# A change to a kernel

A Trainium2 kernel in raw Bass. Each change is traced through the code before it is run; then its result is given, and at the end why.

## The inputs

From the reference program:

~~~python
D_MODEL = 1024
BATCH = 1
SEQ = 256
DEPTH = 1
N_META = 16
BLOCK_Q = 128
EPS = 1e-6
MLA_HEADS = 8
MLA_Q_RANK = 256
MLA_KV_RANK = 256
MLA_NOPE_DIM = 64
MLA_ROPE_DIM = 32
MLA_V_DIM = 64
MLA_QK_DIM = MLA_NOPE_DIM + MLA_ROPE_DIM
ROPE_THETA = 10000.0
DIFF_HEADS = 4
DIFF_HEAD_DIM = 64
DIFF_V_DIM = 2 * DIFF_HEAD_DIM
DIFF_QK_WIDTH = DIFF_HEADS * 2 * DIFF_HEAD_DIM
DIFF_V_WIDTH = DIFF_HEADS * DIFF_V_DIM
NUM_BUCKETS = 32
MAX_DISTANCE = 128
_S1 = MLA_Q_RANK
_S2 = _S1 + MLA_KV_RANK
_S3 = _S2 + MLA_ROPE_DIM
_S4 = _S3 + DIFF_QK_WIDTH
_S5 = _S4 + DIFF_QK_WIDTH
IN_WIDTH = _S5 + DIFF_V_WIDTH
IN_SPLITS = (_S1, _S2, _S3, _S4, _S5)
MIX_WIDTH = MLA_HEADS * MLA_V_DIM + DIFF_V_WIDTH
PEER_HEADS = 8
PEER_N_KEYS = 128
PEER_N_EXPERTS = PEER_N_KEYS * PEER_N_KEYS
PEER_TOPK = 16
PEER_QUERY_DIM = 256
PEER_SUBKEY_DIM = PEER_QUERY_DIM // 2
PEER_CHUNK = 128
MEM_LEN = 256
HEAD_DIM = 64
CONV_CH = D_MODEL // 4
MOBA_WIDTH = D_MODEL // 2
GLA_WIDTH = D_MODEL // 4
def setup_inputs(seed=0):
    out = dict(first_inputs(seed))
    for name, value in second_inputs(seed + 1).items():
        if name != "x":
            out[name + "_2"] = value
    return out
def setup_inputs(seed=0):
    import zlib
    import numpy as np
    out = dict(_drawn_inputs(seed))
    spreads = {}
    factors = {'mla_q_norm': 5.27,
     'mla_kv_norm': 4.521,
     'mla_qk_norm_q': 5.222,
     'mla_qk_norm_k': 5.171,
     'sc_conv_b_2': 6.914,
     'gla_b_gate_2': 8.0,
     'gla_norm_g_2': 4.787,
     'norm_xattn_g_2': 8.0,
     'norm_mem_g_2': 8.0,
     'ffn_conv_b_2': 27.752,
     'norm_ffn_g_2': 8.0}
    for name, (base, spread) in spreads.items():
        noise = np.random.default_rng([zlib.crc32(name.encode()), seed]).standard_normal(out[name].shape)
        drawn = base * np.exp(spread * noise) if base else spread * noise
        out[name] = __import__('jax').numpy.asarray(drawn.astype(out[name].dtype))
    for name, factor in factors.items():
        out[name] = (out[name] * factor).astype(out[name].dtype)
    return out
~~~

## The kernel

This version passes the check below. Parts that the changes do not touch are left out, as marked.

~~~python
from contextlib import ExitStack
import math
import numpy as np
import concourse.bass as bass
from concourse import mybir
F32 = mybir.dt.float32
F32R = mybir.dt.float32r
BF16 = mybir.dt.bfloat16
U32 = mybir.dt.uint32
ALU = mybir.AluOpType
ACT = mybir.ActivationFunctionType
AX = mybir.AxisListType
P = 128
D = 1024
KT = D // P
NQ = 256
# ... lines 17 to 28 left out
PH, NKEYS, TOPK = 8, 128, 16
EARLY = 100
SOFT_AT = 5
EARLY_G = NQ // 4
MH, GH, GDK, GDV, CHUNK = 8, 4, 32, 64, 64
# ... lines 34 to 41 left out
B_EARLY = B_QUERY + 4 * PH
B_BESIDE = B_QUERY + 2 * PH + EARLY - EARLY_G
B_V = B_QUERY + 2 * PH + EARLY
B_PEER = B_V + EARLY
B_IN2 = B_PEER + 2 * (NKEYS - EARLY)
B_OUT2 = B_IN2 + 25
B_FILL = B_OUT2 - 8
B_XQ = B_OUT2 + KT
B_XO = B_XQ + 2
B_FFN = B_XO + 2
# ... lines 52 to 58 stand in the diff
                  ("xattn", 8), ("mem", 8), ("ffn2", 8), ("cw", 6 * FT), ("cb", 2 * FT), ("final", 8)):
    PARAMS[_name] = (sum(n for _, n in PARAMS.values()), _n)
N_PARAMS = sum(n for _, n in PARAMS.values())
CONSTS = {}
# ... lines 63 to 81 left out
class At:
    def __init__(self, first, i=0, stride=0):
        self.first, self.i, self.stride = first, i, stride
    def plus(self, k):
        return At(self.first + k, self.i, self.stride)
    def mod(self, m):
        assert self.stride % m == 0
        return self.first % m
    def div(self, m):
        assert self.stride % m == 0
        return self.value(self.first // m, self.stride // m)
    def value(self, first=None, stride=None):
        first = self.first if first is None else first
        stride = self.stride if stride is None else stride
        return first + self.i * stride if stride else first
def build(nc, dram):
    ctx = ExitStack()
    with ctx:
# ... lines 100 to 102 left out
        def sem(name):
            if name not in sems:
                sems[name] = ctx.enter_context(nc.semaphore(name))
            return sems[name]
# ... lines 107 to 110 left out
        res = sb("res", [P, KT, NQ])
# ... lines 112 to 114 left out
        eps = sb("eps", [P, 8])
# ... lines 116 to 128 left out
        ps = ctx.enter_context(nc.psum_tensor("ps", [P, 8, 512], F32))
# ... lines 130 to 140 left out
        xf = area(KT * NK)
        rt = area(NK)
        rb = area(NK)
# ... lines 144 to 220 left out
        proj2 = area(25, NQ)
        conv_u = area(2, NQ)
        conv_y = area(2, NQ)
# ... lines 224 to 261 left out
        def pcol(name, k=0, rows=P):
            return par[0:rows, PARAMS[name][0] + k:PARAMS[name][0] + k + 1]
# ... lines 264 to 274 left out
        def flat2(a):
            return a.rearrange("p a b -> p (a b)")
        def banks(a, n):
            return ps[:, a:a + n, :].rearrange("p a b -> p (a b)")
# ... lines 279 to 286 left out
        M_PEER = M_QUERY + 2 * PH + EARLY
        M_IN2 = M_PEER
        M_OUT2 = M_IN2 + 25
        M_XQ = M_OUT2 + KT
        M_XO = M_XQ + 2
        M_FFN = M_XO + 2
        R_ATTN, R_MEM, R_PEER, R_MIX, R_XATTN, R_FFN, R_FINAL = range(7)
        DEFERRED = (R_MIX, R_XATTN, R_FFN)
        def normed(r):
            return KT * sum(i not in DEFERRED for i in range(r))
# ... lines 297 to 366 left out
        def _(sp):
# ... lines 368 to 371 left out
            def next_load(n):
                if B_MEM <= n.first - RING < B_OUT:
                    sp.wait_ge(sem("block_used"), n.first - RING + 1)
                else:
                    sp.wait_ge(*rest_taken(n.plus(-RING)))
# ... lines 377 to 379 left out
            def store(c, m):
                if c.first < UNDIVIDED // 2 and not c.stride:
                    sp.wait_ge(sem("undivided_gelu"), c.first + 1)
                else:
                    sp.wait_ge(sem("bank_free"), m.value())
# ... lines 385 to 387 left out
            sp.wait_ge(sem("h_loaded1"), 16)
            for j in range(1, RING):
                load(At(j))
            sp.dma_start(rel_in, dram["rel_bias"]).then_inc(sem("cst_loaded"), 16)
            sp.dma_start(cst, dram["consts"][:, N_CONSTS_KEPT:]).then_inc(sem("cst_loaded"), 16)
            sp.dma_start(kept[:, :], dram["consts"][:, 0:N_CONSTS_KEPT]).then_inc(sem("kept_loaded"), 16)
            for n in range(RING, B_EARLY + LOADS_AHEAD):
                next_load(At(n))
                if n == RING:
                    sp.dma_start(flat2(w_uq), dram["w_uq"]).then_inc(sem("wu_loaded"), 16)
                if n == RING + 1:
                    sp.dma_start(flat2(w_ukv), dram["w_ukv"]).then_inc(sem("wu_loaded"), 16)
                if n == RING + 2:
                    sp.dma_start(flat2(mem_t[:, :, :]), dram["mem_t"]).then_inc(sem("mem_loaded"), 16)
                if n == RING + 5:
                    sp.wait_ge(sem("line_stored"), 16)
                    sp.dma_start(scratch[:, 0:P], scratch[:, P:P + 1].to_broadcast([DH, P, LINE])).then_inc(sem("line_stored"), 16)
                if RING + 8 <= n < RING + 8 + DH:
                    h = n - RING - 8
                    sp.wait_ge(sem("line_stored"), 32)
                    for t in range(2):
                        start = FAR - N_META - P * t
                        src = skewed[h, start:start + P * (LINE - 1)].rearrange("(p j) -> p j", j=LINE - 1)[:, 0:NK]
                        sp.dma_start(bias[:, h, t, :], src).then_inc(sem("bias_loaded"), 16)
# ... lines 412 to 430 left out
            for j in range(RING):
                sp.wait_ge(sem(f"early_stored{j}"), 16 * (EARLY // RING - 1))
            sp.wait_ge(sem("g_ready"), NQ // 4)
# ... lines 434 to 439 left out
            with sp.Fori(0, EARLY // RING - 2) as i:
                for j in range(RING):
                    next_load(At(B_V + RING + LOADS_AHEAD + j, i, RING))
                    sp.wait_ge(sem("act_used"), At(RING + j + 1, i, RING).value())
# ... lines 444 to 447 left out
            left = N_BLOCKS - begin
            with sp.Fori(0, left // RING) as i:
                for j in range(RING):
# ... lines 451 to 456 stand in the diff
                pool.wait_ge(sem("hi_done"), n.value(taken(n.first)))
                s = n.mod(RING)
                for half in (slice(0, D // 2), slice(D // 2, D)):
                    ins = pool.tensor_tensor(w_lo[:, s, half], raw[:, s, half], w_hi[:, s, half].bitcast(F32), ALU.subtract)
                ins.then_inc(sem("lo_pool"), 1)
            def los(a, b):
                for n in range(a, b):
                    if lo_owner(n) == "pool":
                        lo(At(n))
            def norm_lo(r, T):
                for k in range(1, KT, 2):
                    pool.wait_ge(sem("rms_hi"), KT * (operands(r) - 1) + k + 1)
                    pool.tensor_tensor(x_k(1, k, T), xf[:, k * T:(k + 1) * T], x_k(0, k, T).bitcast(F32), ALU.subtract
# ... lines 470 to 481 left out
            def normalise(a, b):
                for u in range(a, b):
# ... lines 484 to 487 left out
                    for t in range(2):
                        s = scores_sb[:, u % 3, t, 0:seen(u, t)]
                        ins = pool.tensor_tensor(s, s, row_inv[:, u % 3, t:t + 1].to_broadcast([P, seen(u, t)]), ALU.mult)
# ... lines 491 to 495 left out
            for c in range(2):
                at = slice(2 * c * NK, 2 * (c + 1) * NK)
                pool.wait_ge(sem(f"h_loaded{c}"), 16)
                pool.tensor_tensor(sq[:, at], flat2(h_t)[:, at], flat2(h_t)[:, at], ALU.mult).then_inc(sem("in_squares"), 1)
            pool.wait_ge(sem("in_squares"), 2)
            pool.tensor_tensor(sq[:, 0:2 * NK], sq[:, 0:2 * NK], sq[:, 2 * NK:4 * NK], ALU.add).then_inc(sem("in_squares"), 1)
# ... lines 502 to 509 left out
            pool.wait_ge(sem("block_used"), UNDIVIDED_IN)
            pool.memset(flat2(q_full), 0.0)
            pool.memset(flat2(k_full), 0.0).then_inc(sem("heads_zero"), 1)
            los(B_IN + 5, B_IN + 7)
            pool.wait_ge(sem("rms_squares"), KT * (R_MEM + 1))
            pool.tensor_tensor(sq[:, 0:4 * NQ], sq[:, 0:4 * NQ], sq[:, 4 * NQ:8 * NQ], ALU.add).then_inc(sem("in_squares"), 1)
            pool.wait_ge(sem("in_squares"), 4)
            pool.tensor_tensor(sq[:, 0:2 * NQ], sq[:, 0:2 * NQ], sq[:, 2 * NQ:4 * NQ], ALU.add).then_inc(sem("in_squares"), 1)
# ... lines 518 to 521 left out
            pool.tensor_tensor(
                bias, bias, con("mask", at=cst).rearrange("p (t k) -> p t k", t=2).unsqueeze(1).to_broadcast([P, DH, 2, NK]),
                ALU.add).then_inc(sem("bias_ready"), 1)
# ... lines 525 to 534 left out
            los(B_V, B_V + 2)
            def even(first, end):
# ... lines 537 to 541 left out
                los(first + RING * rounds, end)
            even(B_V + 2, B_IN2 + 2)
            even(B_IN2 + 2, B_FILL + 2)
            for i in range(MH):
# ... lines 546 to 551 stand in the diff
            los(B_XO, B_FFN)
            normalise(U_X, U_END)
            los(B_FFN, B_FFN + 2)
            for b in range(2):
                pool.wait_ge(sem("rms_squares"), KT * R_FFN + 4 * b + 4)
                pool.tensor_tensor(sq[:, 4 * b * NQ:(4 * b + 2) * NQ], sq[:, 4 * b * NQ:(4 * b + 2) * NQ],
                                   sq[:, (4 * b + 2) * NQ:(4 * b + 4) * NQ], ALU.add).then_inc(sem("squares_folded"), 1)
            even(B_FFN + 2, N_BLOCKS)
        @block.scalar
        def _(act):
            def hi(n):
                s = n.mod(RING)
                act.wait_ge(sem(f"raw_loaded{s}"), n.div(RING) * 16 + 16)
                if n.first >= RING:
                    act.wait_ge(sem("block_used"), n.plus(1 - RING).value())
                act.activation(w_hi[:, s, :], raw[:, s, :], ACT.Copy).then_inc(sem("hi_done"), 1)
            ahead = [0]
            def his(upto):
                while ahead[0] < min(upto, N_BLOCKS):
                    if lo_owner(ahead[0]):
                        hi(At(ahead[0]))
                    ahead[0] += 1
            def evacuate(n, m, dst, rows=P, T=NQ, scale=1.0):
                act.wait_ge(sem("block_used"), n + 1)
                act.activation(dst, ps[0:rows, m % 2, 0:T], ACT.Copy, scale=scale).then_inc(sem("bank_free"), 1)
            def squares(src, k, T, n=1):
                act.activation(sq[:, k * T:(k + n) * T], src, ACT.Square).then_inc(sem("rms_squares"), n)
# ... lines 579 to 583 left out
            def norm_hi(r, T, n, tiles=range(KT)):
                if n:
                    act.wait_ge(sem("block_used"), n)
                for k in tiles:
                    act.wait_ge(sem("rms_xf"), normed(r) + k + 1)
                    act.activation(x_k(0, k, T), xf[:, k * T:(k + 1) * T], ACT.Copy).then_inc(sem("rms_hi"), 1)
            def gained_hi(r, gain, tiles):
                for k in tiles:
                    act.activation(x_k(0, k, NQ), res[:, k, :], ACT.Copy, scale=pcol(gain, k)).then_inc(sem("rms_hi"), 1)
            for c in range(4):
                at = slice(2 * c * NK, 2 * (c + 1) * NK)
                act.dma_start(flat2(h_t)[:, at], dram["h_t"][:, at]).then_inc(sem(f"h_loaded{c}"), 16)
# ... lines 596 to 598 left out
            for c in range(4):
                act.wait_ge(sem(f"h_loaded{c}"), 16)
                for k in range(2 * c, 2 * c + 2):
                    act.activation(in_op[:, 0, k, :], h_t[:, k, :], ACT.Copy, scale=pcol("attn", k)).then_inc(sem("undivided_hi"), 1)
# ... lines 603 to 605 left out
            for c in range(2, 4):
                at = slice(2 * c * NK, 2 * (c + 1) * NK)
                act.activation(sq[:, at], flat2(h_t)[:, at], ACT.Square).then_inc(sem("rms_squares"), KT // 2)
# ... lines 609 to 614 left out
            def evacuate_in(j):
                his(B_IN + j + 3)
                act.wait_ge(sem("block_used"), B_IN + j + 1)
# ... lines 618 to 630 left out
                ins.then_inc(sem("bank_free"), 1)
            def lat_squares(w):
                src, n = ((proj[:, 0:2, N_META:NK], NQ), (proj[:, 2:4, :], NK))[w]
                act.wait_ge(sem("bank_free"), M_IN + 2 * w + 2)
# ... lines 635 to 705 left out
                    act.wait_ge(sem("block_used"), B_MEM + j + 1)
# ... lines 707 to 740 left out
                act.wait_ge(sem("mix_ready"), w + 1)
# ... lines 742 to 769 left out
                act.wait_ge(sem("bank_free"), M_OUT + j + 1)
# ... lines 771 to 782 left out
            act.activation(inverse_ps, rb[:, 0:NQ], ACT.Copy).then_inc(sem("inverse_out"), 1)
            for k in range(KT):
# ... lines 785 to 788 left out
                act.wait_ge(sem("rms_xf"), normed(R_PEER) + k + 1)
# ... lines 790 to 793 left out
                act.wait_ge(sem("bank_free"), M_QUERY + 2 * c + 2)
                act.activation(a_out[:, c, :], ge[:, c, :], ACT.Gelu).then_inc(sem("undivided_gelu"), 1)
            def early(c, m):
                act.wait_ge(sem("block_used"), m.plus(B_QUERY - M_QUERY + 1).value())
                if c.first >= RING:
                    act.wait_ge(sem(f"early_stored{c.mod(RING)}"), c.div(RING) * 16)
                act.activation(a_out[:, c.mod(RING), :], ps[:, m.mod(2), 0:NQ], ACT.Gelu).then_inc(sem("bank_free"), 1)
            act.wait_ge(sem("bank_free"), M_QUERY + UNDIVIDED)
# ... lines 802 to 829 left out
            def chunk(d):
                act.wait_ge(sem("block_used"), d.value(B_PEER + max(2 * d.first, 1), 2 * d.stride))
# ... lines 832 to 846 left out
            act.wait_ge(sem("block_used"), B_IN2 - 3)
# ... lines 848 to 852 left out
            act.dma_start(cst2, dram["consts"][:, N_CONSTS_KEPT:]).then_inc(sem("cst2_loaded"), 16)
            act.dma_start(w_gate, dram["w_gate"]).then_inc(sem("cst2_loaded"), 16)
            act.dma_start(flat2(kv_x), mem_store).then_inc(sem("kv_back"), 16)
            def residual_squares(r):
                for b in range(4):
                    act.wait_ge(sem("res_ready"), 4 * r + b + 1)
                    squares(flat2(res[:, 2 * b:2 * b + 2, :]), 2 * b, NQ, 2)
            his(B_IN2 + 2)
            act.wait_ge(sem("block_used"), B_IN2 - 2)
            for b in range(4):
                act.wait_ge(sem("res_ready"), b + 1)
# ... lines 864 to 870 stand in the diff
            act.activation(z2, z, ACT.Abs).then_inc(sem("gate_step"), 1)
            act.wait_ge(sem("gate_step"), 1)
            act.activation(z2, z2, ACT.Exp, scale=-1.0).then_inc(sem("gate_step"), 1)
            his(B_IN2 + 6)
            act.wait_ge(sem("gate_step"), 2)
            act.activation(z2, z2, ACT.Ln, bias=E_ONE).then_inc(sem("gate_ln"), 1)
            his(B_IN2 + 7)
# ... lines 878 to 880 left out
            for n in range(NCH):
                last = csum[:, CHUNK * n + CHUNK - 1:CHUNK * n + CHUNK]
# ... lines 883 to 887 left out
            act.wait_ge(sem("bank_free"), M_IN2 + 7)
            act.activation(flat2(silu_o), flat2(proj2[:, 22:24, :]), ACT.Silu).then_inc(sem("silu_ready"), 1)
            act.wait_ge(sem("gla_turned"), 1)
            act.activation(flat2(v_gla), banks(2, 2)[0:CHUNK, :], ACT.Copy).then_inc(sem("gla_v"), 1)
            act.activation(flat2(kend_t), ps[0:CHUNK, 4, :], ACT.Copy).then_inc(sem("gla_v"), 1)
# ... lines 893 to 903 left out
            for i, (s, p, o) in enumerate(walk(U_MOBA, U_X)):
                if s is not None and i >= 2:
                    soft(s)
                his(min(B_FILL + 4 + i, B_OUT2 + RING))
                if i == 3:
                    mix_hi(0, y_gla, 6)
                if i == 9:
                    mix_hi(1, conv_y, 0)
                if o is not None:
                    head_out(o)
                if p is not None:
# ... lines 915 to 921 stand in the diff
                squares(res[:, j, :], j, NQ)
            root(R_XATTN, NQ)
            act.activation(eps[:, 5:6], eps[:, 4:5], ACT.Exp)
            soft(U_X)
# ... lines 926 to 937 stand in the diff
                for half, buf in enumerate((conv_a, conv_g)):
                    act.wait_ge(sem("bank_free"), p.value(M_FFN + 2 * p.first + half + 1, 2 * p.stride))
                    if half == 0 and p.first >= 2:
# ... lines 941 to 943 left out
            def silu(p):
                act.wait_ge(sem("conv_done"), p.value(2 * p.first + 1, 2 * p.stride))
                act.activation(act_a[:, p.mod(2), :], conv_a[:, p.mod(2), :], ACT.Silu).then_inc(sem("silu_done"), 1)
            def tile(p):
                n = At(B_FFN + 3 * p.first + 3, p.i, 3 * p.stride)
# ... lines 949 to 963 left out
            his(N_BLOCKS)
            silu(At(FT - 2))
            pair = At(FT - 1)
            act.wait_ge(sem("bank_free"), M_FFN + 2 * (FT - 1) + 1)
# ... lines 968 to 971 left out
            act.activation(act_a[0:HALF, 1, :], conv_g[0:HALF, 1, :], ACT.Silu)
            act.activation(act_a[HALF:P, 1, :], conv_g[0:HALF, 1, :], ACT.Silu).then_inc(sem("silu_done"), 1)
            act.wait_ge(sem("silu_done"), FT)
            act.activation(conv_g[0:HALF, 1, :], conv_g[HALF:P, 1, :], ACT.Copy).then_inc(sem("silu_done"), 1)
# ... lines 976 to 986 stand in the diff
            def step(ins):
                steps[0] += 1
                ins.then_inc(sem("dve_step"), 1)
                dve.wait_ge(sem("dve_step"), steps[0])
# ... lines 991 to 996 left out
            def los(upto):
                while ahead[0] < min(upto, N_BLOCKS):
                    if lo_owner(ahead[0]) == "dve":
                        lo(At(ahead[0]))
                    ahead[0] += 1
            def norm(r, src, gain, T, operand=True, inverted=False):
                if not inverted:
                    inverse_root(r, T)
                def lower(k):
                    dve.wait_ge(sem("rms_hi"), KT * (operands(r) - 1) + k + 1)
                    dve.tensor_tensor(x_k(1, k, T), xf[:, k * T:(k + 1) * T], x_k(0, k, T).bitcast(F32), ALU.subtract
                                      ).then_inc(sem("x_even"), 1)
                for k in range(KT):
                    dve.scalar_tensor_tensor(out=xf[:, k * T:(k + 1) * T], in0=src[:, k, :], scalar=pcol(gain, k),
                                             in1=rb[:, 0:T], op0=ALU.mult, op1=ALU.mult).then_inc(sem("rms_xf"), 1)
                    if operand and k % 2:
                        lower(k - 1)
            def gained_lo(r, gain, tiles=range(KT)):
                for k in tiles:
                    dve.wait_ge(sem("rms_hi"), KT * (operands(r) - 1) + k + 1)
                    dve.scalar_tensor_tensor(out=x_k(1, k, NQ), in0=res[:, k, :], scalar=pcol(gain, k), in1=x_k(0, k, NQ).bitcast(F32),
                                             op0=ALU.mult, op1=ALU.subtract).then_inc(sem("x_odd" if k % 2 else "x_even"), 1)
            def inverse_root(r, T=NQ):
                dve.wait_ge(sem("rms_root"), r + 1)
                step(dve.reciprocal(rb[:, 0:T], rt[:, 0:T]))
# ... lines 1022 to 1034 left out
            dve.tensor_tensor(sq[:, 0:2 * NK], sq[:, 0:2 * NK], sq[:, 4 * NK:6 * NK], ALU.add).then_inc(sem("squares_folded"), 1)
# ... lines 1036 to 1047 left out
            def latent_norm(w):
# ... lines 1049 to 1052 left out
                for k in range(2):
                    ins = dve.scalar_tensor_tensor(out=dst[:, k, :], in0=src[:, k, :], scalar=pcol(gain, k), in1=r,
# ... lines 1055 to 1067 left out
            for k in range(KT):
                ins = dve.scalar_tensor_tensor(out=mem_t[:, k, :], in0=mem_t[:, k, :], scalar=pcol("mem", k), in1=mem_rb,
                                               op0=ALU.mult, op1=ALU.mult)
            ins.then_inc(sem("rms_xf"), KT)
            dve.wait_ge(sem("bank_free"), M_IN + 5)
# ... lines 1073 to 1116 left out
            def soft_in(u):
# ... lines 1118 to 1136 left out
                if x["kind"] == "diff":
                    if u == U_DIFF:
                        dve.wait_ge(sem("bias_ready"), 1)
                    for t in range(2):
                        ins = dve.scalar_tensor_tensor(out=s[t], in0=src[t], scalar=rq[:, 1, t, 2 * h + x["map"]:2 * h + x["map"] + 1],
                                                       in1=bias[:, h, t, 0:seen(u, t)], op0=ALU.mult, op1=ALU.add)
                elif x["kind"] == "moba":
                    rel = con("rel", at=cst2).rearrange("p (t k) -> p t k", t=2)
                    for t in range(2):
                        ins = dve.scalar_tensor_tensor(out=s[t], in0=rel[:, t, 0:seen(u, t)], scalar=2.0 ** (-8.0 * (h + 1) / MH),
# ... lines 1147 to 1164 left out
            def combine(u):
                dve.wait_ge(sem("row_inverse"), u + 1)
                dve.wait_ge(sem("probs_normed"), u)
                for t in range(2):
                    n = seen(u, t)
                    s = scores_sb[:, u % 3, t, 0:n]
                    ins = dve.scalar_tensor_tensor(out=s, in0=s, scalar=row_inv[:, u % 3, t:t + 1], in1=scores_sb[:, (u - 1) % 3, t, 0:n],
# ... lines 1172 to 1185 left out
                                  ALU.subtract).then_inc(sem("mix_lo"), 1)
# ... lines 1187 to 1232 left out
                dve.wait_ge(sem("block_used"), n + 1)
                dve.tensor_tensor(dst, ps[:, bank, 0:NQ], src, ALU.add).then_inc(sem("bank_free"), 1)
# ... lines 1235 to 1244 left out
                dve.wait_ge(sem("block_used"), B_QUERY + w + 1)
                dve.tensor_tensor(dst, ps[:, (M_QUERY + w) % 2, 0:NQ], rb[:, 0:NQ], ALU.mult).then_inc(sem("bank_free"), 1)
# ... lines 1247 to 1259 left out
                                         op0=ALU.mult, op1=ALU.mult).then_inc(sem("rms_xf"), 1)
# ... lines 1261 to 1280 left out
            for j in range(2 * PH):
# ... lines 1282 to 1284 left out
                if j % 2:
                    h = j // 2
                    dve.wait_ge(sem("key_scores_read"), j + 1)
                    for t in range(2):
                        ins = dve.tensor_tensor(cand[:, t, :].rearrange("p (a b) -> p a b", a=TOPK),
# ... lines 1290 to 1319 left out
            for r in range(2):
                step(dve.tensor_copy(cut, left))
                step(dve.tensor_copy(soft_parts[:, r], cut))
                ins = dve.tensor_tensor(soft_parts[:, 2] if r else left, left, soft_parts[:, r], ALU.subtract)
# ... lines 1324 to 1354 left out
                    dve.wait_ge(sem("block_used"), c.value(n, c.stride if c.first < EARLY else 2 * c.stride))
# ... lines 1356 to 1373 left out
                dve.wait_ge(sem("bank_free"), M_PEER - RING + 1 + c)
# ... lines 1375 to 1390 left out
            dve.wait_ge(sem("block_used"), B_IN2 - 3)
# ... lines 1392 to 1394 left out
            def add_sum(r):
                for b in range(4):
                    if b < 3:
                        dve.wait_ge(sem("sum_ready"), 3 * r + b + 1)
                    else:
                        dve.wait_ge(sem("block_used"), (B_IN2, N_BLOCKS)[r])
                    two = flat2(res[:, 2 * b:2 * b + 2, :])
                    dve.tensor_tensor(two, ps[:, 4 + b, :], two, ALU.add).then_inc(sem("res_ready"), 1)
# ... lines 1403 to 1408 left out
            def evacuate_in2(j):
                while at_in2[0] <= j:
# ... lines 1411 to 1413 left out
                    dve.wait_ge(sem("block_used"), B_IN2 + k + 1)
                    dve.scalar_tensor_tensor(out=proj2[:, tile, :], in0=ps[:, (M_IN2 + k) % 2, 0:NQ],
                                             scalar=0.125 if 6 <= tile < 10 else 1.0, in1=rb[:, 0:NQ], op0=ALU.mult, op1=ALU.mult
                                             ).then_inc(sem("bank_free"), 1)
# ... lines 1418 to 1430 left out
            dve.wait_ge(sem("bank_free"), M_IN2 + 3)
            dve.scalar_tensor_tensor(out=qd, in0=proj2[:, 18, :], scalar=GDK ** -0.5, in1=e_pos, op0=ALU.mult, op1=ALU.mult)
            dve.tensor_tensor(kd, proj2[:, 19, :], e_neg, ALU.mult).then_inc(sem("gla_qk"), 1)
            dve.wait_ge(sem("gla_exp"), 3)
            dve.tensor_tensor(e_end, e_end, proj2[:, 19, :], ALU.mult).then_inc(sem("gla_end"), 1)
# ... lines 1436 to 1443 left out
            for n in range(NCH - 1):
                dve.wait_ge(sem("gla_update"), n + 1)
                step(dve.tensor_tensor(upd[:, n, :], ps[:, 2 + n % 2, 0:256], con("gblk", at=cst2), ALU.mult))
                ins = dve.scalar_tensor_tensor(out=state[:, n + 1, :], in0=state[:, n, :], scalar=decay[:, n:n + 1],
# ... lines 1448 to 1465 left out
            dve.tensor_tensor(flat2(y_gla), flat2(y_gla), flat2(silu_o), ALU.mult).then_inc(sem("mix_ready"), 1)
# ... lines 1467 to 1472 left out
            for i, (s, p, o) in enumerate(walk(U_MOBA, U_X)):
# ... lines 1474 to 1477 left out
                if s is not None and i >= 2:
                    soft_in(s)
                if 1 <= i <= 8:
# ... lines 1481 to 1506 stand in the diff
            for j in range(2):
                dve.wait_ge(sem("block_used"), B_XQ + j + 1)
                dve.scalar_tensor_tensor(out=q_x[:, j, :], in0=ps[:, (M_XQ + j) % 2, 0:NQ], scalar=0.125, in1=rb[:, 0:NQ],
                                         op0=ALU.mult, op1=ALU.mult).then_inc(sem("bank_free"), 1)
# ... lines 1511 to 1523 stand in the diff
                done = B_FFN + 1 + half if p.first == 0 else B_FFN + 3 * p.first + half
                dve.wait_ge(sem("block_used"), p.value(done, 3 * p.stride))
                dve.tensor_tensor(up_out[:, half, p.mod(2), :], ps[:, half, 0:NQ], rb[:, 0:NQ], ALU.mult
                                  ).then_inc(sem("bank_free"), 1)
            def conv(p):
                for half, buf in enumerate((conv_a, conv_g)):
                    dve.wait_ge(sem("tap_done"), p.value(2 * p.first + half + 1, 2 * p.stride))
                    for back, done in ((1, "conv_step"), (2, "conv_done")):
                        a = PARAMS["cw"][0] + 3 * half + 2 - back
                        dve.scalar_tensor_tensor(out=buf[:, p.mod(2), back:NQ], in0=up_out[:, half, p.mod(2), 0:NQ - back],
                                                 scalar=par[:, bass.ds(p.value(a + 6 * p.first, 6 * p.stride), 1)],
                                                 in1=buf[:, p.mod(2), back:NQ], op0=ALU.mult, op1=ALU.add
# ... lines 1536 to 1542 left out
            def gated(p, used):
# ... lines 1544 to 1546 left out
                if used is not None:
                    dve.wait_ge(sem("block_used"), used)
# ... lines 1549 to 1581 left out
            dve.wait_ge(sem("block_used"), N_BLOCKS - 3)
            dve.tensor_tensor(up_out[:, 1, 1, :], ps[:, 0, 0:NQ], rb[:, 0:NQ], ALU.mult).then_inc(sem("bank_free"), 1)
            dve.wait_ge(sem("tap_done"), 2 * (FT - 1) + 1)
            for back, done in ((1, "conv_step"), (2, "conv_done")):
                dve.scalar_tensor_tensor(out=conv_g[:, 1, back:NQ], in0=up_out[:, 1, 1, 0:NQ - back],
                                         scalar=pcol("cw", 6 * (FT - 1) + 5 - back), in1=conv_g[:, 1, back:NQ],
                                         op0=ALU.mult, op1=ALU.add).then_inc(sem(done), 1)
                if back == 1:
                    dve.wait_ge(sem("conv_step"), 2 * (FT - 1) + 1)
# ... lines 1591 to 1597 stand in the diff
                return ((w_hi[:, s, wa:wb], k_hi), (w_hi[:, s, wa:wb], k_lo), (w_lo[:, s, wa:wb], k_hi))
            def arrived(n):
                pe.wait_ge(*rest_taken(n))
            def project(n, m_bank, T=NQ, free=None, ready=None, tiles=range(KT), last=KT - 1, x=x_k, first=0):
                if first in tiles:
                    arrived(n)
                    if free is not None:
                        pe.wait_ge(*free)
                for k in tiles:
                    if ready is not None and ready(k) is not None:
                        pe.wait_ge(*ready(k))
                    for j, (w, xp) in enumerate(parts(n.mod(RING), k * P, k * P + P, x(0, k, T), x(1, k, T))):
                        mm = pe.matmul(ps[:, m_bank, 0:T], w, xp, start=(k == first and j == 0), stop=(k == last and j == 2))
                if last in tiles:
                    mm.then_inc(sem("block_used"), 1)
            def bank_free(m):
                return (sem("bank_free"), m - 1) if m >= 2 else None
            def projections(n, m, count, T=NQ, ready=None):
                for j in range(count):
                    project(At(n + j), (m + j) % 2, T, bank_free(m + j), ready if j == 0 else None)
# ... lines 1618 to 1622 left out
            def norm(r, T, bank=2):
                for k in range(KT):
                    norm_sum(r, k, T, bank)
            def operand(r):
                return lambda k: (sem("x_odd" if k % 2 else "x_even"), KT // 2 * (operands(r) - 1) + k // 2 + 1)
# ... lines 1628 to 1646 left out
            def undivided_in(j):
# ... lines 1648 to 1664 left out
                mm.then_inc(sem("block_used"), 1)
# ... lines 1666 to 1757 left out
            pe.wait_ge(sem("bank_free"), M_IN + 13)
# ... lines 1759 to 1776 left out
            def memory(j, tiles=range(KT)):
                if j < 4:
                    n = B_MEM + j
                    if tiles[0] == 0:
                        pe.wait_ge(sem(f"raw_loaded{n % RING}"), 16 * (n // RING) + 16)
                        pe.wait_ge(sem("rms_xf"), KT * (R_MEM + 1))
# ... lines 1783 to 1787 left out
                    if tiles[-1] == KT - 1:
                        mm.then_inc(sem("block_used"), 1)
# ... lines 1790 to 1796 left out
            def scores(u):
# ... lines 1798 to 1801 left out
                for t in range(2):
                    c, n = slice(P * t, P * t + P), seen(u, t)
                    half = slice(64 * (h % 2), 64 * (h % 2) + 64)
                    if x["kind"] == "mla":
                        q, k = q_full[:, h, c], k_full[:, h, 0:n]
                    elif x["kind"] == "diff":
                        half = slice(64 * x["map"], 64 * x["map"] + 64)
# ... lines 1809 to 1815 stand in the diff
                    mm = pe.matmul(ps[:, b + t, 0:n], q, k, start=True, stop=True)
                mm.then_inc(sem("scores_done"), 1)
            def outputs_out(o):
                one = 0 < o - HEADS - DH <= MH
# ... lines 1820 to 1892 left out
            pe.wait_ge(sem("bank_free"), M_OUT)
# ... lines 1894 to 1918 left out
                project(At(B_OUT + j), out_bank_of(j), NQ, (sem("bank_free"), M_OUT + j - 1))
# ... lines 1920 to 1929 left out
                pe.wait_ge(sem("bank_free"), M_QUERY + 2 * j + 1)
# ... lines 1931 to 1943 left out
            last = B_BESIDE - B_EARLY - 1
# ... lines 1945 to 1954 left out
            def beside(i, first=False):
                for j in range(RING):
# ... lines 1957 to 1965 left out
                    project(At(B_BESIDE + j, i, RING), m.mod(2), NQ, (sem("bank_free"), m.plus(-1).value()))
# ... lines 1967 to 1969 left out
            def expand(n, b, first, last):
# ... lines 1971 to 1977 left out
                        mm.then_inc(sem("sum_ready"), 1)
                mm.then_inc(sem("block_used"), 1)
            def expand_tokens(n, b, first=False):
# ... lines 1981 to 1987 left out
                mm.then_inc(sem("block_used"), 1)
# ... lines 1989 to 1999 left out
            def chunk(d, turn=False):
                n = At(B_PEER + 1 + 2 * d.first, d.i, 2 * d.stride)
                project(n, (d.first + 1) % 2, NQ, (sem("gelu_done"), d.value()) if d.first else None)
# ... lines 2003 to 2016 left out
            pe.wait_ge(sem("bank_free"), M_PEER)
            project(At(B_PEER), 0, NQ)
# ... lines 2019 to 2024 left out
            arrived(At(B_IN2 - 1))
            pe.wait_ge(sem("acts_ready"), NKEYS)
            expand(At(B_IN2 - 1), (NKEYS - 1) % 2, False, True)
            keep_warm(8, 3)
            def project_in2(j, count=1):
# ... lines 2030 to 2040 stand in the diff
            for n in range(NCH):
                c = slice(CHUNK * n, CHUNK * n + CHUNK)
                for f in range(2):
                    pe.transpose(banks(2, 2)[0:CHUNK, n * 256 + f * P:n * 256 + f * P + P], proj2[:, 20 + f, c], ident)
                mm = pe.transpose(ps[0:CHUNK, 4, n * P:n * P + P], e_end[:, c], ident)
            mm.then_inc(sem("gla_turned"), 1)
            project_in2(7)
            pe.wait_ge(sem("gla_v"), 2)
            pe.wait_ge(sem("gla_qk"), 1)
            for h in range(GH):
                r = slice(GDK * h, GDK * h + GDK)
# ... lines 2052 to 2084 left out
            pe.wait_ge(sem("bank_free"), M_IN2 + 11)
            for t in range(2):
                for f in range(4):
                    mm = pe.transpose(ps[:, 6 + t, f * P:f * P + P], proj2[:, 14 + f, P * t:P * t + P], ident)
                mm.then_inc(sem("mv_turned"), 1)
            project_in2(12, 3)
# ... lines 2091 to 2093 left out
            project_in2(15)
            scores(U_MOBA + 1)
            project_in2(16)
            pe.wait_ge(sem("mv_ready"), 2)
            def mixed_k(part, k, T):
# ... lines 2099 to 2106 stand in the diff
                elif p is not None:
                    pe.wait_ge(sem("mix_lo"), 1)
                    first_out2((6, 7))
                    moba_done(4)
                    first_out2((2, 3))
# ... lines 2112 to 2126 stand in the diff
            scores(U_X)
            scores(U_X + 1)
            project(At(B_XQ + 1), (M_XQ + 1) % 2, NQ, None, None, range(KT // 2, KT))
            pe.wait_ge(sem("bank_free"), M_XO)
            def cross_out(b, k, tiles=range(4)):
                n = At(B_XO + b)
                if k == 0:
                    arrived(n)
                for f in tiles:
                    a = (2 * f + k) * P
# ... lines 2137 to 2142 stand in the diff
                if s is not None:
                    return
                part = 0 if p is not None else 1
                pe.wait_ge(sem("y_ready"), HEADS + DH + MH + 2)
# ... lines 2147 to 2155 left out
                    free = (sem("bank_free"), p.value(M_FFN + 2 * p.first - 1 + half, 2 * p.stride)) if p.first else None
# ... lines 2157 to 2172 left out
            def down_pair():
# ... lines 2174 to 2182 left out
                        mm.then_inc(sem("sum_ready"), 1)
                mm.then_inc(sem("block_used"), 1)
# ... lines 2185 to 2192 left out
            project(At(N_BLOCKS - 4), 0, NQ, (sem("bank_free"), M_FFN + 2 * (FT - 1) - 1))
# ... lines 2194 to 2204 left out
    half = ROPE // 2
# ... lines 2206 to 2228 left out
def layout(a):
    def lay(name):
        return np.asarray(a[name], np.float32)
    def tiles(w):
# ... lines 2233 to 2241 left out
    half = ROPE // 2
# ... lines 2243 to 2258 left out
    at = 0
# ... lines 2260 to 2290 left out
    for half in range(2):
# ... lines 2292 to 2314 left out
def kernel(**inputs):
# ... lines 2316 to 2319 left out
    dram = {name: nc.dram_tensor(name, a.shape, F32, kind="ExternalInput").ap() for name, a in arrays.items()}
    dram["out"] = nc.dram_tensor("out", (P, KT * NQ), F32, kind="ExternalOutput").ap()
# ... lines 2322 to 2324 left out
~~~

## The check

Each version is built for the chip and then run in the instruction-level simulator with its race detector on. The run must end, and the outputs must be finite and agree with the reference within bounds. A version can fail by a data race, a semaphore race, a deadlock, NaN or inf, wrong values, a read of memory that it has not written, or a refusal by the build. The simulator fills memory that was never written with NaN and refuses most reads of bytes that still belong to an earlier tile.

## Change 1, to the kernel above

~~~diff
--- before.py
+++ after.py
@@ -52,7 +52,7 @@
 N_BLOCKS = B_FFN + 3 * FT - 1
 HALF = FF - P * (FT - 1)
 assert HALF == P // 2 and FT % 4 == 2
-IN2_ORDER = [24, 18, 19, 20, 21, 22, 23, 14, 15, 16, 17, 6, 10, 7, 11, 2, 8, 12, 3, 9, 13, 4, 5, 0, 1]
+IN2_ORDER = [24, 18, 19, 20, 21, 22, 23, 14, 15, 16, 17, 6, 10, 7, 11, 2, 4, 8, 12, 9, 13, 3, 5, 0, 1]
 PARAMS = {}
 for _name, _n in (("attn", 8), ("qn", 2), ("kvn", 2), ("qkq", 1), ("qkk", 1), ("tail", 1), ("qkp", 2), ("dq", 1), ("dk", 1), ("lam", 4),
                   ("subln", 1), ("ffn", 8), ("mix", 8), ("scw", 6), ("scb", 2), ("gate_b", 1), ("gla", 1),
@@ -451,6 +451,10 @@
                     next_load(At(begin + j, i, RING))
             for n in range(N_BLOCKS - left % RING, N_BLOCKS):
                 next_load(At(n))
+            for f in (0, 2):
+                at = slice(2 * f * NQ, 2 * (f + 1) * NQ)
+                sp.wait_ge(sem("rms_xf"), normed(R_FINAL) + f + 1)
+                sp.dma_start(dram["out"][:, at], xf[:, at]).then_inc(sem("out_stored"), 16)
         @block.gpsimd
         def _(pool):
             def lo(n):
@@ -546,6 +550,7 @@
                 los(B_FILL + 2 + i, B_FILL + 3 + i)
                 normalise(U_MOBA + i, U_MOBA + i + 1)
             pool_at[0] = B_OUT2 + 2
+            pool.wait_ge(sem("mix_lo"), 2)
             add_squares(R_XATTN, B_OUT2)
             los(pool_at[0], B_XO)
             pool.wait_ge(sem("x_odd"), KT // 2 * operands(R_XATTN))
@@ -864,7 +869,7 @@
                 gained_hi(R_MIX, "mix", range(2 * b, 2 * b + 2))
             residual_squares(0)
             root(R_MIX, NQ)
-            his(B_IN2 + 4)
+            his(B_IN2 + 6)
             act.wait_ge(sem("gate_product"), 1)
             act.activation(z, ps[:, 2, 0:NQ], ACT.Identity, bias=pcol("gate_b")).then_inc(sem("gate_z"), 1)
             act.wait_ge(sem("gate_z"), 1)
@@ -915,7 +920,7 @@
                     probs_out(p)
             for j in range(KT):
                 his(B_OUT2 + j + (3 if j < KT - 1 else 4))
-                if j == KT // 2:
+                if j == 0:
                     sqrt_table()
                 act.wait_ge(sem("bank_free"), M_OUT2 + j + 1)
                 gained_hi(R_XATTN, "xattn", (j,))
@@ -926,12 +931,20 @@
             attention(U_X, U_END, 1)
             his(B_FFN + 2)
             sqrt_table()
+            def two_squares(j):
+                squares(flat2(res[:, 2 * j:2 * j + 2, :]), 2 * j, NQ, 2)
             for b in range(2):
+                act.wait_ge(sem("cross_added"), b + 1)
+                gained_hi(R_FFN, "ffn2", range(4 * b, 4 * b + 2))
+                if b:
+                    two_squares(0)
                 act.wait_ge(sem("bank_free"), M_XO + b + 1)
-                gained_hi(R_FFN, "ffn2", range(4 * b, 4 * b + 4))
-                his(B_FFN + 2 + b)
-                squares(flat2(res[:, 4 * b:4 * b + 4, :]), 4 * b, NQ, 4)
+                gained_hi(R_FFN, "ffn2", range(4 * b + 2, 4 * b + 4))
+            for j in range(1, 4):
+                two_squares(j)
+            his(B_FFN + 3)
             root(R_FFN, NQ)
+            act.activation(eps[:, 5:6], eps[:, 4:5], ACT.Silu)
             def pvar(name, per, k, p):
                 return par[:, bass.ds(p.value(PARAMS[name][0] + k + per * p.first, per * p.stride), 1)]
             def taps(p):
@@ -976,11 +989,11 @@
             sqrt_table()
             residual_squares(1)
             root(R_FINAL, NQ)
-            for f in range(2):
-                at = slice(4 * f * NQ, 4 * (f + 1) * NQ)
-                act.wait_ge(sem("rms_xf"), normed(R_FINAL) + 4 * f + 4)
+            for f in (1, 3):
+                at = slice(2 * f * NQ, 2 * (f + 1) * NQ)
+                act.wait_ge(sem("rms_xf"), normed(R_FINAL) + f + 1)
                 act.dma_start(dram["out"][:, at], xf[:, at]).then_inc(sem("out_stored"), 16)
-            act.wait_ge(sem("out_stored"), 32)
+            act.wait_ge(sem("out_stored"), 64)
         @block.vector
         def _(dve):
             steps = [0]
@@ -1481,26 +1494,29 @@
                     evacuate_in2(16 + i)
                 if i == 5:
                     mix_lower(0, y_gla, 6)
-                if i == 6:
-                    dve.wait_ge(sem("bank_free"), M_IN2 + 23)
-                    step(dve.tensor_tensor(flat2(conv_u), flat2(proj2[:, 2:4, :]), flat2(proj2[:, 4:6, :]), ALU.mult))
-                if i in (6, 7):
-                    t = i - 6
-                    w = [pcol("scw", 3 * t + j) for j in range(3)]
-                    step(dve.tensor_scalar(conv_y[:, t, :], conv_u[:, t, :], w[2], pcol("scb", t), ALU.mult, ALU.add))
+                if i in (3, 6):
+                    t = i // 6
+                    dve.wait_ge(sem("bank_free"), M_IN2 + (17, 23)[t])
+                    step(dve.tensor_tensor(conv_u[:, t, :], proj2[:, 2 + t, :], proj2[:, 4 + t, :], ALU.mult))
+                    step(dve.tensor_scalar(conv_y[:, t, :], conv_u[:, t, :], pcol("scw", 3 * t + 2), pcol("scb", t), ALU.mult, ALU.add))
+                if i in (4, 7):
+                    t = i // 7
                     for back in (1, 2):
-                        step(dve.scalar_tensor_tensor(out=conv_y[:, t, back:NQ], in0=conv_u[:, t, 0:NQ - back], scalar=w[2 - back],
-                                                      in1=conv_y[:, t, back:NQ], op0=ALU.mult, op1=ALU.add))
-                if i == 8:
-                    dve.wait_ge(sem("bank_free"), M_IN2 + 25)
-                    dve.tensor_tensor(flat2(conv_y), flat2(conv_y), flat2(proj2[:, 0:2, :]), ALU.mult).then_inc(sem("mix_ready"), 1)
+                        step(dve.scalar_tensor_tensor(out=conv_y[:, t, back:NQ], in0=conv_u[:, t, 0:NQ - back],
+                                                      scalar=pcol("scw", 3 * t + 2 - back), in1=conv_y[:, t, back:NQ],
+                                                      op0=ALU.mult, op1=ALU.add))
+                if i in (7, 8):
+                    t = i - 7
+                    dve.wait_ge(sem("bank_free"), M_IN2 + 24 + t)
+                    ins = dve.tensor_tensor(conv_y[:, t, :], conv_y[:, t, :], proj2[:, t, :], ALU.mult)
+            ins.then_inc(sem("mix_ready"), 1)
             mix_lower(1, conv_y, 0)
             finish(U_X - 1)
             for k in range(KT):
-                los(B_OUT2 + k + 3)
                 add_residual(B_OUT2 + k, (M_OUT2 + k) % 2, res[:, k, :], res[:, k, :])
                 if k:
                     gained_lo(R_XATTN, "xattn", (k - 1,))
+                los(B_OUT2 + k + 3)
             gained_lo(R_XATTN, "xattn", (KT - 1,))
             los(B_XQ + 2)
             inverse_root(R_XATTN)
@@ -1511,13 +1527,21 @@
                 if j == 0:
                     soft_in(U_X)
             attention(U_X, U_END, 1)
-            for b in range(2):
-                dve.wait_ge(sem("block_used"), B_XO + b + 1)
-                four = flat2(res[:, 4 * b:4 * b + 4, :])
-                dve.tensor_tensor(four, banks(2 + 2 * b, 2), four, ALU.add).then_inc(sem("bank_free"), 1)
-                los(B_FFN + 1)
-                dve.wait_ge(sem("bank_free"), M_XO + b + 1)
-                gained_lo(R_FFN, "ffn2", range(4 * b, 4 * b + 4))
+            def add_cross(b, half):
+                if half == 0:
+                    dve.wait_ge(sem("cross_half"), b + 1)
+                else:
+                    dve.wait_ge(sem("block_used"), B_XO + b + 1)
+                at = 4 * b + 2 * half
+                two = flat2(res[:, at:at + 2, :])
+                dve.tensor_tensor(two, ps[:, 2 + 2 * b + half, :], two, ALU.add).then_inc(sem("bank_free" if half else "cross_added"), 1)
+            add_cross(0, 0)
+            add_cross(0, 1)
+            gained_lo(R_FFN, "ffn2", range(0, 2))
+            add_cross(1, 0)
+            gained_lo(R_FFN, "ffn2", range(2, 4))
+            add_cross(1, 1)
+            gained_lo(R_FFN, "ffn2", range(4, KT))
             los(B_FFN + 2)
             inverse_root(R_FFN)
             def scale(p, half):
@@ -1591,7 +1615,12 @@
             dve.wait_ge(sem("silu_done"), FT + 1)
             gated(At(FT - 1), N_BLOCKS - 2)
             add_sum(1)
-            norm(R_FINAL, res, "final", NQ, operand=False)
+            for k in range(KT):
+                step(dve.tensor_scalar(xf[:, k * NQ:(k + 1) * NQ], res[:, k, :], pcol("final", k), None, ALU.mult))
+            inverse_root(R_FINAL)
+            for f in range(4):
+                two = xf[:, 2 * f * NQ:2 * (f + 1) * NQ].rearrange("p (a b) -> p a b", a=2)
+                dve.tensor_tensor(two, two, rb[:, 0:NQ].unsqueeze(1).to_broadcast([P, 2, NQ]), ALU.mult).then_inc(sem("rms_xf"), 1)
         @block.tensor
         def _(pe):
             def parts(s, wa, wb, k_hi, k_lo):
@@ -1809,7 +1838,7 @@
                         q, k = dqn[half, h, c], dkn[half, h, 0:n]
                     elif x["kind"] == "moba":
                         if t == 0 and h % 2 == 0:
-                            pe.wait_ge(sem("bank_free"), M_IN2 + (13, 15, 18, 21)[h // 2])
+                            pe.wait_ge(sem("bank_free"), M_IN2 + (13, 15, 19, 21)[h // 2])
                         q, k = proj2[half, 6 + h // 2, c], proj2[half, 10 + h // 2, 0:n]
                     else:
                         q, k = q_x[half, h // 2, c], kv_x[half, h // 2, 0:n]
@@ -2030,11 +2059,11 @@
                 projections(B_IN2 + j, M_IN2 + j, count, NQ, operand(R_MIX) if j == 0 else None)
             project_in2(0)
             norm(R_MIX, NQ)
-            project_in2(1)
+            project_in2(1, 2)
             pe.wait_ge(sem("bank_free"), M_IN2 + 1)
             pe.wait_ge(sem("cst2_loaded"), 32)
             pe.matmul(ps[:, 2, 0:NQ], w_gate, proj2[0:16, 24, :], start=True, stop=True).then_inc(sem("gate_product"), 1)
-            project_in2(2, 5)
+            project_in2(3, 4)
             pe.wait_ge(sem("gate_z"), 1)
             pe.wait_ge(sem("bank_free"), M_IN2 + 5)
             pe.wait_ge(sem("gla_end"), 1)
@@ -2099,8 +2128,9 @@
                 return first_op[:, part, k, :]
             def moba_done(heads):
                 pe.wait_ge(sem("y_ready"), HEADS + DH + heads)
-            def first_out2(tiles):
-                project(At(B_OUT2), M_OUT2 % 2, NQ, bank_free(M_OUT2), None, tiles, last=5, x=mixed_k, first=6)
+            def first_out2(tiles, j=0):
+                project(At(B_OUT2 + j), (M_OUT2 + j) % 2, NQ, bank_free(M_OUT2 + j) if j == 0 else None, None, tiles, last=5,
+                        x=mixed_k, first=6)
             def fill_moba(s, p):
                 if s is not None:
                     project_in2(17 + s - U_MOBA)
@@ -2112,15 +2142,18 @@
                 else:
                     moba_done(6)
                     first_out2((4,))
+                    pe.wait_ge(sem("bank_free"), M_OUT2)
+                    first_out2((6, 7, 2, 3, 4), 1)
             attention(U_MOBA, U_X, 2, fill_moba)
             pe.wait_ge(sem("mix_lo"), 2)
             first_out2((0, 1))
             moba_done(MH)
             first_out2((5,))
-            for j in range(1, KT):
+            first_out2((0, 1, 5), 1)
+            for j in range(2, KT):
                 project(At(B_OUT2 + j), (M_OUT2 + j) % 2, NQ, bank_free(M_OUT2 + j), x=mixed_k)
+            projections(B_XQ, M_XQ, 1, NQ, operand(R_XATTN))
             mixed_sum(R_XATTN)
-            projections(B_XQ, M_XQ, 1, NQ, operand(R_XATTN))
             project(At(B_XQ + 1), (M_XQ + 1) % 2, NQ, bank_free(M_XQ + 1), None, range(KT // 2))
             pe.wait_ge(sem("bank_free"), M_XQ + 1)
             pe.wait_ge(sem("kv_back"), 16)
@@ -2137,6 +2170,8 @@
                     for j, (w, x) in enumerate(parts(n.mod(RING), a, a + P, x_k(0, KT - 2 + k, NQ), x_k(1, KT - 2 + k, NQ))):
                         mm = pe.matmul(ps[:, 2 + 2 * b + f // 2, (f % 2) * NQ:(f % 2 + 1) * NQ], w, x,
                                        start=(k == 0 and j == 0 and f % 2 == 0), stop=(k == 1 and j == 2), skip_group_check=True)
+                    if k == 1 and f == 1:
+                        mm.then_inc(sem("cross_half"), 1)
                 if k == 1:
                     mm.then_inc(sem("block_used"), 1)
             def first_heads(s, p):
~~~

### Trace

1. The hunks, in order.
 - `IN2_ORDER` moves tiles 4 and 3.
 - SP gains two output DMAs on `rms_xf` and `out_stored`.
 - Pool gains a wait for `mix_lo` 2.
 - ACT runs `his(B_IN2 + 6)` before the gate and `sqrt_table` at j == 0.
 - The R_FFN operand on ACT is split by `cross_added`; a dummy Silu is added.
 - ACT stores two output quarters and waits for 64.
 - On DVE the short convolution is split by tile, and `los` moves behind `add_residual`.
 - `add_cross` halves use `cross_half` and `cross_added`; the final norm is rewritten.
 - PE changes: moba wait 19, gate after three blocks, OUT2 block 1 started early, XQ before `mixed_sum`, and the `cross_half` increment.

2. Does the new order match every count? Positions 11 to 24 hold 6, 10, 7, 11, 2, 4, 8, 12, 9, 13, 3, 5, 0, 1.
 - Head pairs: tiles 6/10 end at 12 (wait 13), 7/11 at 14 (15), 8/12 at 18 (19), 9/13 at 20 (21). These are the four constants on PE.
 - Convolution: t=0 needs tiles 2 and 4, positions 15 and 16, wait 17. t=1 needs 3 and 5, positions 21 and 22, wait 23.
 - Tile 0 waits 24 and tile 1 waits 25.
 - Positions 0 to 10 are unchanged, so the waits +1, +3, +7 and +11 still hold.

3. Can the DVE wait on its own later evacuation? `evacuate_in2(16 + i)` stands ahead of the convolution. At i=3 it has reached 19 against 17. At i=6 it has reached 22, count 23. At i=7 the count is 24, at i=8 it is 25. No self-wait arises.

4. Are the convolution's read-after-writes ordered? The product, first tap and both back taps all pass through `step`, which waits on `dve_step`. The i=7 multiply of tile 0 reads taps finished at i=4; at i=8 tile 1 reads taps finished at i=7.

5. `ins.then_inc(sem("mix_ready"), 1)` now stands after the loop, while ACT waits for it at i == 9. Could that hold ACT up for ever? The increment is attached to the i=8 multiply and fires when that instruction completes, not at the Python line. The i=7 multiply precedes it in DVE's strict FIFO with its pipeline flush, so `mix_ready` 2 covers both tiles.

6. Gate on PE: `project_in2(1, 2)` then the product. PE needs the operands of B_IN2+2. ACT's `his(B_IN2 + 6)` issues hi(B_IN2+2) before the later ones, and hi(B_IN2+5) waits for `block_used` B_IN2+6-RING. The value of RING is left out. With 4 the wait is B_IN2+2, with 3 it is B_IN2+3, and PE reaches B_IN2+3 before the gate. The counts close. DVE's lo inside `evacuate_in2` is on left-out lines.

7. OUT2 block 1: PE waits for `bank_free` M_OUT2, which equals `bank_free(M_OUT2 + 1)`, so its bank is evacuated. Tiles (6, 7, 2, 3, 4) start the group at k=6, and (0, 1, 5) end it at k=5 with one `block_used`, after block 0's increment. Both groups sit in different banks, so neither clears the other's bits. Tiles 0 and 1 follow the `mix_lo` 2 wait and 5 follows `moba_done(MH)`.

8. Can `arrived(B_OUT2 + 1)` starve? ACT's `his(B_FILL + 4 + i)` covers it from i=6, and pool's `los` range reaches it at i=7, ahead of its normalise. If DVE owns the block, its `los` in the moba loop is among the left-out lines. The visible later one comes after `add_residual(B_OUT2, ...)`. This stays a small residual risk. For later k, the previous trip's `los(B_OUT2 + k + 2)` already covers block B_OUT2+k+1.

9. Pool's wait for `mix_lo` 2: DVE raises it after normalised heads that pool has already finished, so no cycle is visible. XQ before `mixed_sum`: XQ block 0 needs the R_XATTN operands and `bank_free` M_XQ-1, neither of which needs the root. Its evacuation waits for `rb`, and PE reaches the sum before waiting for bank M_XQ+1. No cycle.

10. Cross halves. `cross_half` is attached at k=1, f=1, the last write to bank 2+2b; f=2 and 3 write bank 3+2b. DVE therefore reads bank 2 while PE writes bank 3, and bank 4 while PE writes 5. By the PSUM page of the Trainium skill a collision needs the same bank and quadrant, so these are clean. The second half waits for `block_used` B_XO+b+1. `bank_free` still rises twice in all.

11. Does the early R_FFN operand overwrite something PE reads? `cross_out` reads x tiles 6 and 7. ACT writes 0 and 1 after `cross_added` 1, 2 and 3 after M_XO+1, 4 and 5 after `cross_added` 2, and 6 and 7 only after M_XO+2. DVE writes lows 4 to 7 after `add_cross(1, 1)`. XQ's reads precede `cross_half` on PE. Nothing is overwritten early.

12. The explicit DVE wait for `bank_free` before `gained_lo` is gone. The VectorE page of the Trainium skill warns that the flush does not make a same-engine read-after-write safe. Here `gained_lo` waits for `rms_hi` k+1, and ACT raises that only after waiting for the add's completion (`cross_added` or `bank_free`). The chain covers all eight tiles.

13. Squares: 2+2+2+2 gives the same 8 of `rms_squares`. Pool's first fold at +4 sees tiles 0 to 3, the second at +8 sees 4 to 7.

14. `los(B_FFN + 1)` left the DVE cross loop. It could have prepared block B_XO+1, which `add_cross(1, 0)` needs. Pool has `los(B_XO, B_FFN)`, but `lo_owner` and the DVE `attention` body are left out. The printed lines prove no cycle, so this is the second unclosed point.

15. Final norm: eight gained products are each stepped, and `inverse_root` steps `rb`. Four in-place multiplies raise `rms_xf` to normed(R_FINAL)+1..4 = 25..28. SP waits 25 and 27 for quarters 0 and 2; ACT waits 26 and 28 for 1 and 3. Four DMAs give 64, and ACT waits for the full 64. The broadcast operand [P, 2, NQ] matches `two`. `add_sum(1)` waits for all PE blocks before `xf` is rewritten.

16. The dummy Silu rewrites `eps[:, 5:6]` from initialised `eps[:, 4:5]`, as the Exp does. It is legal and harmless.

17. Weighing: counts, banks and orders close. The riskiest new access is DVE's read of `res` in `gained_lo` without its own wait, closed by the `rms_hi` wait. What stays open is a possible deadlock through the unseen `los` coverage of blocks B_XO+1 or B_OUT2+1. The forecast is a pass.

Verdict before the run: it passes the check (chance of passing: 71 in 100).

### Result

The version failed with a data race.

~~~text
RaceCondition: Single-core race (core 0)
READ(res) without proper synchronization with prior op WRITE(res) which is DVE instruction #1539, but this READ is only synchronized with DVE instructions through #1538.
Prior Instruction I-4474 : DVE TensorTensor wait:S[sum_ready]>=4 out=[dt.float32@res_set:[[2048, 128], [1, 512]]] in=[dt.float32@ps_set+2048:[[4096, 128], [1, 512]], dt.float32@res_set:[[2048, 128], [1, 512]]] op=AluOpType.add  update:S[res_ready]++1
Current Instruction I-4481 : DVE TensorScalarPtr out=[dt.float32@big_set+2176:[[32768, 128], [1, 256]]] in=[dt.float32@res_set:[[2048, 128], [1, 256]], dt.float32@par_set+250:[[258, 128], [1, 1]]] op0=AluOpType.mult reverse0=False op1=AluOpType.bypass reverse1=False apply_transpose=False is_tensor_scalar_addr=False is_scalar_tensor_tensor=False is_tensor_tensor_scan=False negate_second_output=False  update:S[dve_step]++1
~~~

## Trying a fix

The earlier write is the first add of `add_sum(1)`: its wait `sum_ready` 4 is 3*1+0+1, it writes 512 columns of `res` and raises `res_ready`. The current read is a tensor-scalar over 256 columns with a `par` column, raising `dve_step`: the k=0 product of the new final loop. The write is DVE instruction #1539, but the read is ordered only through #1538. Before the change, `norm` began with `inverse_root`, whose `rms_root` wait came behind ACT's `res_ready` waits in `residual_squares(1)`. The rewritten loop puts the products first and loses that wait. `step` waits only after its own instruction. A repair must show the first add complete before the first product, by a wait or an explicit drain. Two rounds of four make `res_ready` 8; one wait there covers all eight tiles, whereas moving `inverse_root` back would undo the change. The cross-attention reads keep their `rms_hi` waits.

~~~diff
--- before.py
+++ after.py
@@ -1616,4 +1616,5 @@
             gated(At(FT - 1), N_BLOCKS - 2)
             add_sum(1)
+            dve.wait_ge(sem("res_ready"), 8)
             for k in range(KT):
                 step(dve.tensor_scalar(xf[:, k * NQ:(k + 1) * NQ], res[:, k, :], pcol("final", k), None, ALU.mult))
~~~

All four adds of the second round must have completed before any product reads `res`, so both this read and those of tiles 2 to 7 are ordered. The increments precede the wait on DVE and depend only on PE, so no cycle arises. The remaining risk is `xf` being written before the root: an aliased buffer on a left-out line may still have a reader. The printed FFN waits make that unlikely, and the output counts close at 28 and 64. Chance of passing: 87 in 100.

The patched version passed the check.

The run confirms that the wait orders the reads of `res`, and the check found no second fault behind the first. The patched version was not run on a chip. The patch cures the fault. It keeps the change. A wait for 5 ahead of the first product and later counts for later pairs was not tried.

## Why change 1 failed

The rule comes from the message: on DVE, same-engine order is not synchronisation. A read needs a wait or an explicit drain that shows the earlier write complete, even when both run on DVE. Before the change these lines had it through ACT, in the wait that opened the norm.

On a chip, three further adds stand between the pair. The VectorE page measured that one intervening DVE operation removes the stale read, so by that measurement only the checker objects here. This exact sequence was not run on a chip.

The trace in hindsight. Step 15 went wrong. It checked "eight gained products are each stepped" and the later waits, but never asked what orders the first product after `add_sum(1)`. It took "`add_sum(1)` waits for all PE blocks" as enough. That covers the PSUM sums, not completion of DVE's own writes to `res`.

Step 12 had applied exactly this rule to `gained_lo`, so step 17 named a place that was already closed. Its "counts, banks and orders close" was false for the first product of the final loop.

Step 3 mixed index and count: at i=3 the index is 19 and the count 20. Step 5 leaned on the pipeline flush, which the VectorE page says is no fence. The patched version keeps that `mix_ready` code and passes. The deadlocks left open in steps 8 and 14 did not occur in the patched version, which keeps those lines.

To carry over. When a reordering moves DVE reads ahead of a cross-engine wait, check whether that wait was also what proved DVE's own earlier writes complete. A `step` placed after the reader does not replace it for the first reader.
